# A change to a kernel

A Trainium2 kernel in raw Bass. Each change is traced through the code before it is run; then its result is given, and at the end why.

## The inputs

From the reference program:

~~~python
D_MODEL = 1024
BATCH = 1
SEQ = 1024
DEPTH = 1
HEAD_DIM = 64
BLOCK_Q = 128
NORM_EPS = 1e-6
NEG_INF = -1e30
ATTN_SCALE = HEAD_DIM ** -0.5
SWA_HEADS = 4
SWA_KV_HEADS = 2
SWA_GROUP = SWA_HEADS // SWA_KV_HEADS
SWA_WINDOW = 128
FOX_HEADS = 4
SB_HEADS = 4
DSA_HEADS = 4
IDX_HEADS = 4
IDX_DIM = 64
IDX_SCALE = IDX_DIM ** -0.5
DSA_TOPK_MAX = 256
T5_BUCKETS = 32
T5_MAX_DISTANCE = 128
T5_HEADS = SWA_HEADS + DSA_HEADS
N_BRANCHES = 4
BRANCH_WIDTH = 4 * HEAD_DIM
N_GROUPS = 4
EXPERTS_PER_GROUP = 8
N_EXPERTS = N_GROUPS * EXPERTS_PER_GROUP
EXPERT_FF = 512
TOP_K_IN_GROUP = 2
MOE_BLOCK = 128
IN_COLS = sum(IN_SPLITS)
kernel_name = 'hybrid_gated_swa_fox_stickbreak_dsa_hmoe'
_drawn_inputs = setup_inputs
def setup_inputs(seed: int = 0) -> dict:
    key = jax.random.key(seed)
    ks = jax.random.split(key, 17)
    f32 = jnp.float32
    nrm = lambda k, shp: jax.random.normal(k, shp, f32)
    return {
        'x': nrm(ks[0], (BATCH, SEQ, D_MODEL)),
        'norm_mix_g': 1.0 + 0.02 * nrm(ks[1], (DEPTH, D_MODEL)),
        'w_in': nrm(ks[2], (DEPTH, D_MODEL, IN_COLS)) * D_MODEL ** -0.5,
        'forget_bias': jax.random.uniform(ks[3], (DEPTH, FOX_HEADS), f32, 1.0, 5.0),
        'attn_sinks': 0.5 * nrm(ks[4], (DEPTH, SWA_HEADS)),
        'qk_gain': 1.0 + 0.02 * nrm(ks[5], (DEPTH, 3, 2, HEAD_DIM)),
        'w_branch': nrm(ks[6], (DEPTH, N_BRANCHES, BRANCH_WIDTH, D_MODEL)) * BRANCH_WIDTH ** -0.5,
        'w_out': nrm(ks[7], (DEPTH, D_MODEL, D_MODEL)) * D_MODEL ** -0.5,
        't5_table': 0.5 * nrm(ks[8], (T5_BUCKETS, T5_HEADS)),
        'norm_ffn_g': 1.0 + 0.02 * nrm(ks[9], (DEPTH, D_MODEL)),
        'w_router_group': nrm(ks[10], (DEPTH, D_MODEL, N_GROUPS)) * D_MODEL ** -0.5,
        'b_router_group': 0.01 * nrm(ks[11], (DEPTH, N_GROUPS)),
        'w_router_expert': nrm(ks[12], (DEPTH, D_MODEL, N_EXPERTS)) * D_MODEL ** -0.5,
        'b_router_expert': 0.01 * nrm(ks[13], (DEPTH, N_EXPERTS)),
        'w_expert_up': nrm(ks[14], (DEPTH, N_EXPERTS, D_MODEL, 2 * EXPERT_FF)) * D_MODEL ** -0.5,
        'w_expert_down': nrm(ks[15], (DEPTH, N_EXPERTS, EXPERT_FF, D_MODEL)) * EXPERT_FF ** -0.5,
    }
def setup_inputs(seed=0):
    import zlib
    import numpy as np
    out = dict(_drawn_inputs(seed))
    spreads = {}
    factors = {'attn_sinks': 200.0, 'qk_gain': 4.021, 'b_router_group': 10.437, 'b_router_expert': 3.004}
    for name, (base, spread) in spreads.items():
        noise = np.random.default_rng([zlib.crc32(name.encode()), seed]).standard_normal(out[name].shape)
        drawn = base * np.exp(spread * noise) if base else spread * noise
        out[name] = jnp.asarray(drawn.astype(out[name].dtype))
    for name, factor in factors.items():
        out[name] = (out[name] * factor).astype(out[name].dtype)
    return out
~~~

## The kernel

This version passes the check below. Parts that the changes do not touch are left out, as marked.

~~~python
from contextlib import ExitStack, contextmanager
import numpy as np
import concourse.bass as bass
from concourse import mybir
ALU = mybir.AluOpType
ACT = mybir.ActivationFunctionType
AX = mybir.AxisListType.X
F32 = mybir.dt.float32
FR = mybir.dt.float32r
BF16 = mybir.dt.bfloat16
I32 = mybir.dt.int32
U32 = mybir.dt.uint32
P = 128
D = 1024
T = 1024
KC = D // P
NT = T // P
HALF = 512
HD = 64
NH = 4
# ... lines 21 to 25 left out
QK_CHUNKS = 17
# ... lines 27 to 29 left out
V_ROW = V_HEADS * (HD + 1)
TOPK = 256
BAND = 2 * P
# ... lines 33 to 36 left out
GROUPS, PER_GROUP, EXPERTS, FF = 4, 8, 32, 512
MAX_BLOCKS = 48
SLOTS = (MAX_BLOCKS + 4) * P
PAIR, RING, RAW = 2, 4, 12
UP_PAIRS, DOWN_PAIRS = KC // PAIR, FF // P // PAIR
PAIRS = UP_PAIRS + DOWN_PAIRS
FOUND = 4
@contextmanager
def semaphores(nc):
    made = []
    def sem(name):
        made.append(nc.alloc_semaphore(name))
        return made[-1]
    yield sem
    nc.clear_and_free_semaphores(made)
    nc.all_engine_barrier()
def next_address(nc):
    return (nc.sbuf_base + 31) // 32 * 32
def multiply(pe, out, lhs, rhs, after_first=None):
    for k, ((a_hi, a_lo), (b_hi, b_lo)) in enumerate(zip(lhs, rhs)):
        pe.matmul(out, a_hi, b_hi, start=(k == 0), stop=False)
        pe.matmul(out, a_hi, b_lo, start=False, stop=False)
        last = pe.matmul(out, a_lo, b_hi, start=False, stop=(k == len(lhs) - 1))
        if k == 0 and after_first is not None:
            after_first()
    return last
# ... lines 63 to 66 left out
def build(nc, a, out):
    def dram(name, shape, dt=F32):
        return nc.dram_tensor(name, shape, dt, kind="Internal").ap()
    qkh = dram("qkh", (QK_CHUNKS * P, T))
    qkl = dram("qkl", (QK_CHUNKS * P, T))
    vtok = dram("vtok", (T, V_ROW))
    gatesT = dram("gatesT", (4 * KC, P, T))
    crow = dram("crow", (2, NH, 4, T))
    t5line = dram("t5line", (2, NH, T5_LINE))
    h2d = dram("h2d", (T, D))
    slots = dram("slots", (SLOTS, 2), I32)
    with ExitStack() as top:
# ... lines 79 to 84 stand in the diff
            sel_at = {i: sum(range(3, i + 1)) for i in range(2, NT)}
            late = mem.enter_context(ExitStack())
            with ExitStack() as early:
                hT = [early.enter_context(nc.sbuf_tensor(f"hT{n}", [P, KC, T], FR)) for n in ("_hi", "_lo")]
                stream = GateStream(nc, early, early.enter_context(semaphores(nc)))
                project(nc, a, ident, hT, stream, selm, sel_at, qkh, qkl, vtok)
                slots_qk = HeadSlots(nc, late, late.enter_context(semaphores(nc)))
# ... lines 92 to 101 stand in the diff
        sb = lambda n, s, d=F32: c.enter_context(nc.sbuf_tensor(n, s, d))
        self.raw = [sb(f"gs_raw{s}", [P, KC * P]) for s in range(3)]
# ... lines 104 to 109 stand in the diff
        self.w_low = sem("gs_w_low")
V_PIECES = 6
GATE_PIECE = V_PIECES + QK_CHUNKS
UNITS = [(i, h) for i in (7, 2, 6, 3, 5, 4) for h in range(NH)]
PICK_PAIRS = ((7, 2), (6, 3), (5, 4))
FIRST_UNIT_CHUNK = 5
EARLY_ROUNDS = (QK_CHUNKS - FIRST_UNIT_CHUNK - 2) + (QK_CHUNKS - FIRST_UNIT_CHUNK - 6)
def project(nc, a, ident, hT, stream, selm, sel_at, qkh, qkl, vtok):
# ... lines 118 to 121 left out
    with ExitStack() as c:
        sb = lambda n, s, d=F32: c.enter_context(nc.sbuf_tensor(n, s, d))
        sem = c.enter_context(semaphores(nc))
        raw, wh, wl = stream.raw, stream.wh, stream.wl
        w_loaded, w_high, w_low = stream.w_loaded, stream.w_high, stream.w_low
# ... lines 127 to 138 left out
        oh, ol = stream.out_parts
# ... lines 140 to 145 left out
        r = xt[0:2]
# ... lines 147 to 153 stand in the diff
        g_loaded = sem("pj_g_loaded")
# ... lines 155 to 174 left out
        rectified = sem("pj_rectified")
# ... lines 176 to 196 left out
        def _(sp):
# ... lines 198 to 201 left out
            def load(p):
                if p >= 3:
                    sp.wait_ge(w_low, p - 2)
                if p < 4:
                    src, n = a["w_v0"][p], 2 * HALF
                elif p < V_PIECES:
                    src, n = a["w_v1"][p - 4], 4 * V1
                elif p < GATE_PIECE:
                    src, n = a["w_qk"][p - V_PIECES], KC * P
                else:
                    src, n = a["w_gate"][p - GATE_PIECE], KC * P
                sp.dma_start(raw[p % 3][:, 0:n], src).then_inc(w_loaded[p % 3], 16)
            def store_v(n):
# ... lines 215 to 217 left out
                sp.dma_start(vtok[t * P:(t + 1) * P, f:f + w], v_stage[n % 2][:, 0:w]).then_inc(v_stored[n % 2], 16)
            def store(k):
                sp.wait_ge(o_low, k + 1)
# ... lines 221 to 229 stand in the diff
            load_x(3)
# ... lines 231 to 276 left out
            def low(p):
                pool.wait_ge(w_high, p + 1)
                hi, lo, src = parts_of(p)
                pool.tensor_tensor(lo, src, hi.bitcast(F32), ALU.subtract).then_inc(w_low, 1)
# ... lines 281 to 462 left out
        def _(pe):
            pe.wait_ge(consts, 6)
            def turn_x(t):
                pe.wait_ge(x_scaled, t + 1)
                if t >= 2:
                    pe.wait_ge(h_low, t - 1)
                for k in range(KC):
                    last = pe.transpose(pt[t % 2][:, k, :], xt[t % 3][:, k * P:(k + 1) * P], ident[:, :])
                last.then_inc(x_turned, 1)
# ... lines 472 to 513 left out
            def v_tile(n, halves, w, between={}):
# ... lines 515 to 519 left out
                for q in range(KC):
# ... lines 521 to 524 left out
                    last = pe.matmul(bank[:, 0:w], hT[1][:, q, rows], halves[0][:, q, :], start=False, stop=(q == KC - 1))
                    if q == KC - 1:
# ... lines 527 to 535 stand in the diff
            for n in range(NT, 2 * NT):
# ... lines 537 to 541 left out
            for k in range(2, QK_CHUNKS):
                first = (k - FIRST_UNIT_CHUNK) * 4
# ... lines 544 to 547 left out
                if normed(k - 1):
# ... lines 549 to 554 stand in the diff
        sem = c.enter_context(semaphores(nc))
# ... lines 556 to 569 left out
        go = [sb(f"sg_go{s}", [P, T]) for s in range(2)]
# ... lines 571 to 577 stand in the diff
        lines_made = sem("sg_lines_made")
# ... lines 579 to 591 left out
        gated = sem("sg_gated")
# ... lines 593 to 596 left out
        place = lambda k: (GATE_PIECE + k) % 3
        side = lambda k: (GATE_PIECE + k) % 2
# ... lines 599 to 601 left out
            def load(k):
                sp.wait_ge(w_low, GATE_PIECE + k - 2)
                sp.dma_start(raw[place(k)][:, :], a["w_gate"][k]).then_inc(w_loaded[place(k)], 16)
# ... lines 605 to 639 left out
            def low(k):
                pool.wait_ge(w_high, GATE_PIECE + k + 1)
                w2 = wh[side(k)][:, :, :].rearrange("p k n -> p (k n)")
                pool.tensor_tensor(wl[side(k)][:, :, :].rearrange("p k n -> p (k n)"), raw[place(k)][:, :],
                                   w2.bitcast(F32), ALU.subtract).then_inc(w_low, 1)
# ... lines 645 to 682 left out
        def _(act):
# ... lines 684 to 689 left out
            def high(k):
                act.wait_ge(w_loaded[place(k)], raw_count(k))
                act.wait_ge(gated, k * 2 - 2)
                act.activation(wh[side(k)][:, :, :], raw[place(k)][:, :].rearrange("p (k n) -> p k n", k=KC),
                               ACT.Copy).then_inc(w_high, 1)
            def sigmoid(k):
                for h in range(2):
# ... lines 697 to 703 stand in the diff
                if k + 2 < NG:
# ... lines 705 to 707 left out
        def _(dve):
# ... lines 709 to 732 left out
            for number, pair in enumerate(PICK_PAIRS):
# ... lines 734 to 757 left out
                if number == 1:
# ... lines 759 to 764 left out
                    for h in range(NH):
                        half = slice(h % 2 * BAND, (h % 2 + 1) * BAND)
                        dve.tensor_scalar(slots.t5[:, NH + h, :], tp[2 + h // 2][:, half], slots.far[:, h:h + 1], None,
                                          ALU.subtract).then_inc(tiles_made, 1)
                    dve.tensor_scalar(slots.sink_neg[:, :], slots.sink[:, :], -1.0, None, ALU.mult).then_inc(sink_done, 1)
            dve.wait_ge(picked, n)
            dve.wait_ge(tiles_made, 2 + NH)
# ... lines 772 to 784 stand in the diff
                    pe.wait_ge(table_set, 2)
# ... lines 786 to 796 left out
    def __init__(self, sem):
        self.sem, self.n = sem, 0
# ... lines 799 to 803 left out
KINDS = ("sb", "dsa", "swa", "fox")
# ... lines 805 to 817 left out
    def __init__(self, nc, c, sem):
        sb = lambda n, s, d=F32: c.enter_context(nc.sbuf_tensor(n, s, d, side="right"))
        self.parts = {n: [] for n in ("q", "kh", "kl", "qc")}
        self.shared, self.shared_at = [], []
        self.t5 = sb("at_t5", [P, 2 * NH, BAND])
        self.t5_at = nc.sbuf_top
        self.far = sb("at_far", [P, NH])
        self.sink = sb("at_sink", [P, NH])
        self.sink_neg = sb("at_sink_neg", [P, NH])
        self.identb = sb("at_identb", [P, P], BF16)
        self.causal = sb("at_causal", [P, P], BF16)
        self.strict = sb("at_strict", [P, P], BF16)
        self.loaded = [sem(f"at_qk_loaded{s}") for s in range(SLOTS_QK)]
        self.masks_done = sem("at_masks_done")
        self.zeroed = sem("at_zeroed")
        self.add(nc, c, (0, 1))
# ... lines 834 to 845 left out
def load_head(sp, slots, H, qkh, qkl, crow):
# ... lines 847 to 857 left out
    if kind == "fox":
        sp.dma_start(slots.qc[s][0:HD, :].bitcast(F32), q[0]).then_inc(slots.loaded[s], 16)
        sp.dma_start(slots.kl[s][0:HD, :].bitcast(F32), k[1]).then_inc(slots.loaded[s], 16)
        sp.dma_start(slots.qc[s][HD:HD + 4, :].bitcast(F32), crow[0, h]).then_inc(slots.loaded[s], 16)
        sp.dma_start(slots.kl[s][HD:HD + 4, :].bitcast(F32), crow[1, h]).then_inc(slots.loaded[s], 16)
# ... lines 863 to 869 stand in the diff
# ... lines 870 to 885 left out
    ORDER = [branch[kind] for kind in KINDS]
# ... lines 887 to 890 left out
    with ExitStack() as c:
        sb = lambda n, s, d=F32: c.enter_context(nc.sbuf_tensor(n, s, d))
        sem = c.enter_context(semaphores(nc))
# ... lines 894 to 899 left out
        keep_at, keep = [], []
# ... lines 901 to 928 left out
        ROW = 4 * T
# ... lines 930 to 936 left out
            def __init__(self, name, high_at, low_at):
                self.raw = over(f"{name}_raw", [P, T], low_at)
                self.high = over(f"{name}_high", [P, T], high_at, FR)
                self.low = over(f"{name}_low", [P, T], low_at, FR)
# ... lines 941 to 950 left out
# ... lines 951 to 956 stand in the diff
# ... lines 957 to 967 left out
        made = sem("at_made")
        o_low = sem("mg_o_low")
        g_loaded = [sem(f"mg_g_loaded{s}") for s in range(4)]
# ... lines 971 to 974 left out
        gated = sem("mg_gated")
# ... lines 976 to 982 left out
        scaled = sem("or_scaled")
# ... lines 984 to 1019 left out
        def o_parts(g):
            pair, half, _ = groups[g][2]
            H = 2 * pair
# ... lines 1023 to 1026 left out
        def _(sp):
# ... lines 1028 to 1087 left out
            for tile in range(NT):
# ... lines 1089 to 1091 left out
                    load_x(tile + 2)
# ... lines 1093 to 1104 stand in the diff
                pool.tensor_tensor(lo, raw, hi.bitcast(F32), ALU.subtract).then_inc(o_low, 1)
        @block.scalar
        def _(act):
# ... lines 1108 to 1200 left out
        def _(dve):
# ... lines 1202 to 1295 left out
            for n in range(NP):
# ... lines 1297 to 1306 left out
                dve.tensor_tensor(tmp[m % 2], s_ps[n % 2][:, :], gt[n % 4], ALU.mult).then_inc(gated, 1)
                dve.wait_ge(gated, n + 1)
# ... lines 1309 to 1317 stand in the diff
            wo_lo(4)
# ... lines 1319 to 1361 left out
        def _(pe):
# ... lines 1363 to 1508 left out
            turn_x2(LAST, KC // 2, KC, NT + 1)
# ... lines 1510 to 1528 stand in the diff
    src = view[e] if isinstance(e, int) else view[bass.ds(e, 1)].rearrange("a p k f -> p (a k) f")
    sp.dma_start(ring.raw[slot][:, :, :], src[:, k:k + PAIR, :]).then_inc(ring.w_loaded[slot], 16)
def split_high(act, ring, slot, r):
    act.activation(ring.wh[r][:, :, :], ring.raw[slot][:, :, :], ACT.Copy).then_inc(ring.w_high, 1)
# ... lines 1533 to 1535 left out
def route_and_experts(nc, a, ident, lg, eblk, pairs, slots, h2d, out, ring, landed):
    with ExitStack() as c:
        sb = lambda n, s, d=F32: c.enter_context(nc.sbuf_tensor(n, s, d))
        sem = c.enter_context(semaphores(nc))
# ... lines 1540 to 1544 left out
        goh = sb("rt_goh", [P, NT, GROUPS])
# ... lines 1546 to 1553 left out
        eoh = [sb(f"rt_eoh{k}", E8) for k in range(2)]
# ... lines 1555 to 1557 left out
        full = sb("rt_full", [P, 2, NT, EXPERTS], BF16)
        ones = sb("rt_ones", [P, P], BF16)
        before = sb("rt_before", [P, P], BF16)
        steps = sb("rt_steps", [P, NT])
# ... lines 1562 to 1564 left out
        base = sb("rt_base", [P, EXPERTS])
# ... lines 1566 to 1570 left out
        spot = sb("rt_spot", [P, P], BF16)
# ... lines 1572 to 1577 stand in the diff
        halfc = sb("rt_halfc", [1, MAX_BLOCKS // 2])
        evens = sb("rt_evens", [1, MAX_BLOCKS // 2])
        empty = sb("rt_empty", [P, SLOTS // P, 2], I32)
        FC = FF // P
        wh, wl = ring.wh, ring.wl
        w_loaded, w_high, w_low, used = ring.w_loaded, ring.w_high, ring.w_low, ring.used
        ids_x = [sb(f"ex_ids_x{s}", [P, 2], I32) for s in range(2)]
        ids_o = [sb(f"ex_ids_o{s}", [P, 2], I32) for s in range(2)]
        xg = [sb(f"ex_xg{s}", [P, D]) for s in range(2)]
        xa = [sb(f"ex_xa{s}", [P, D]) for s in range(2)]
        xh = [sb(f"ex_xh{s}", [P, KC, P], FR) for s in range(2)]
        xl = [sb(f"ex_xl{s}", [P, KC, P], FR) for s in range(2)]
        gl = sb("ex_gl", [P, FF])
        act_ = sb("ex_act", [P, FF])
        ah = sb("ex_ah", [P, FC, P], FR)
        al = sb("ex_al", [P, FC, P], FR)
        xp = c.enter_context(nc.psum_tensor("ex_xp", [P, KC, P], F32))
        gp = c.enter_context(nc.psum_tensor("ex_gp", [P, FF], F32))
        upp = c.enter_context(nc.psum_tensor("ex_upp", [P, FF], F32))
        ap_ = c.enter_context(nc.psum_tensor("ex_ap", [P, FC, P], F32))
        yp = c.enter_context(nc.psum_tensor("ex_yp", [P, D], F32))
# ... lines 1599 to 1601 left out
        slot = xa[1][:, 768:1024].rearrange("p (t e) -> p t e", t=NT)
        at_spot = [xa[0][:, k * HALF:(k + 1) * HALF].bitcast(BF16).rearrange("p (t s) -> p t s", t=NT) for k in range(2)]
        cmp = xa[1][:, 512:768].rearrange("p (e t) -> p e t", e=EXPERTS)
        ranks = yp[:, 0:NT * EXPERTS].rearrange("p (t e) -> p t e", t=NT)
# ... lines 1606 to 1608 left out
        zeroed = sem("rt_zeroed")
# ... lines 1610 to 1621 left out
        ids_o_loaded = [sem(f"ex_ids_o_loaded{s}") for s in range(2)]
        gathered = [sem(f"ex_gathered{s}") for s in range(2)]
        scattered = [sem(f"ex_scattered{s}") for s in range(2)]
# ... lines 1625 to 1631 left out
        a_turned = sem("ex_a_turned")
# ... lines 1633 to 1638 stand in the diff
        trips = lambda eng: eng.value_load(pairs[0:1, 0:1], min_val=EXPERTS // 2 - 1, max_val=MAX_BLOCKS // 2 - 1)
# ... lines 1640 to 1660 stand in the diff
                    if j == UP_PAIRS:
                        e = expert(b)
                    sp.wait_ge(w_low, position(b, j) - RAW + 1)
                    load_pair(sp, a, ring, place(s, j), e, j)
# ... lines 1665 to 1672 left out
        def _(dve):
# ... lines 1674 to 1676 left out
            def step(ins):
                done[0] += 1
                ins.then_inc(d, 1)
                dve.wait_ge(d, done[0])
# ... lines 1681 to 1683 left out
            QJ = [P, NT, GROUPS, PER_GROUP]
            g = lg[:, :, 0:GROUPS]
            e = lg[:, :, GROUPS:GROUPS + EXPERTS].rearrange("p t (q j) -> p t q j", q=GROUPS)
            def first_max(oh, scores, top, rank, work, k):
                step(dve.tensor_tensor(work, scores, bc(top, [P, NT, k]), ALU.is_equal))
                step(dve.tensor_tensor(work, work, rank.unsqueeze(1).to_broadcast([P, NT, k]), ALU.mult))
# ... lines 1690 to 1698 stand in the diff
            marks["group"] = done[0]
# ... lines 1700 to 1716 left out
            step(dve.tensor_tensor(cmp, count[:, :].unsqueeze(2).to_broadcast(S),
                                   steps[:, :].unsqueeze(1).to_broadcast(S), ALU.is_gt))
# ... lines 1719 to 1727 stand in the diff
                for k in range(2):
# ... lines 1729 to 1731 left out
            def number_tokens(b):
                dve.wait_ge(ids_summed, b + 1)
                dve.tensor_scalar(found[:, b:b + 1], ids_ps[:, b, 0:1], ids_ps[:, b, 1:2], float(T), ALU.add,
                                  ALU.add).then_inc(ids_ready, 1)
            def find_next(b):
                step(dve.tensor_scalar(shifted[:, :, :], posf[:, :, :], -float(b * P), None, ALU.add))
                dve.wait_ge(ids_ready, b)
                find(b, shifted)
# ... lines 1740 to 1745 stand in the diff
                                   evens[:, :], ALU.is_gt))
# ... lines 1747 to 1764 left out
            def low(b, s, j, skipped=0):
                dve.wait_ge(w_high, position(b, j) + 1 - skipped)
                split_low(dve, ring, place(s, j), place(s, j) % RING)
            def x_lo(b, s):
                dve.wait_ge(x_high, b + 1)
                dve.tensor_tensor(xl[s][:, :, :], xp[:, :, :], xh[s][:, :, :].bitcast(F32), ALU.subtract).then_inc(x_low, 1)
            def gate_up(b, last_up):
                dve.wait_ge(silu_done, b + 1)
                dve.wait_ge(used, last_up)
                dve.tensor_tensor(act_[:, :], upp[:, :], gl[:, :], ALU.mult).then_inc(act_made, 1)
            def a_lo(b):
                dve.wait_ge(a_high, b + 1)
                dve.tensor_tensor(al[:, :, :], ap_[:, :, :], ah[:, :, :].bitcast(F32), ALU.subtract).then_inc(a_low, 1)
            low_in_route(IN_ROUTE[0])
            low_in_route(IN_ROUTE[1])
            x_lo(0, 0)
            low_in_route(IN_ROUTE[2])
# ... lines 1782 to 1792 stand in the diff
            n = trips(dve)
# ... lines 1794 to 1805 left out
            low(n * 2, 0, 3)
# ... lines 1807 to 1815 stand in the diff
            def const(ins):
                ins.then_inc(consts, 1)
            F = dict(allow_small_or_imprecise_dtypes=True)
            const(pool.iota(rank4[:, :], pattern=[[-1, GROUPS]], base=GROUPS, channel_multiplier=0, **F))
# ... lines 1820 to 1840 stand in the diff
            pool.sem_inc(ring.w_loaded[0], 16)
            pool.sem_inc(ring.w_loaded[1], 16)
# ... lines 1843 to 1919 left out
        def _(act):
            act.sem_inc(ring.w_high, FIRST)
            act.preload_act_table_set("natural_log_exp_and_others")
            def high_in_route(p):
                act.wait_ge(ring.w_loaded[p], 16)
# ... lines 1925 to 1935 stand in the diff
                act.wait_ge(used, position(b, j) - RING + 1)
                split_high(act, ring, place(s, j), place(s, j) % RING)
            def loads(it, s):
                return it * 16 + 16 + 16 * s
            def x_hi(b, s):
                act.wait_ge(x_turned, b + 1)
                act.activation(xh[s][:, :, :], xp[:, :, :], ACT.Copy).then_inc(x_high, 1)
            def silu(b):
                act.wait_ge(g_made, b + 1)
                act.activation(gl[:, :], gp[:, :], ACT.Silu).then_inc(silu_done, 1)
            def a_hi(b):
                act.wait_ge(a_turned, b + 1)
                act.activation(ah[:, :, :], ap_[:, :, :], ACT.Copy).then_inc(a_high, 1)
            def scale(b, s, it, last_down):
                act.wait_ge(ids_o_loaded[s], it * 16 + 16)
                act.wait_ge(scattered[s], it * 16 + 16)
                act.wait_ge(used, last_down)
                act.activation(xa[s][:, :], yp[:, :], ACT.Copy, scale=ids_o[s][:, 1:2].bitcast(F32)).then_inc(scaled, 1)
# ... lines 1954 to 1974 left out
            high(n * 2, 0, 3, loads(n, 0))
# ... lines 1976 to 1989 stand in the diff
            flat = lambda ap: ap.rearrange("p t e -> p (t e)")
            pe.wait_ge(consts, CONSTS)
            pe.wait_ge(d, marks["full"])
# ... lines 1993 to 2003 left out
            def sum_ids(b):
                for k in range(2):
                    pe.wait_ge(d, marks["at_spot", b, k])
                    for t in range(NT):
                        last = pe.matmul(ids_ps[:, b, :], at_spot[k][:, t, :], number[:, t, :],
                                         start=(k == 0 and t == 0), stop=(k == 1 and t == NT - 1))
                last.then_inc(ids_summed, 1)
            sum_ids(0)
            pe.wait_ge(d, marks["ebcol"])
# ... lines 2013 to 2021 stand in the diff
                    pe.wait_ge(x_low, b)
                for k in range(KC):
                    last = pe.transpose(xp[:, k, :], xg[s][:, k * P:(k + 1) * P], ident[:, :])
                last.then_inc(x_turned, 1)
# ... lines 2026 to 2038 left out
            def up(b, s, first, r0, between=None):
# ... lines 2040 to 2042 left out
                for j in range(UP_PAIRS):
                    pe.wait_ge(w_low, first + j + 1)
# ... lines 2045 to 2062 stand in the diff
            pe.wait_ge(planned, 1)
            n = trips(pe)
            with pe.Fori(0, n) as it:
                for s in range(2):
                    b = it * 2 + s
                    up(b + 1, 1 - s, position(b, 0), place(s, 0), lambda j: turn_x(b + 2, s, it * 16 + 32) if j == 1 else None)
# ... lines 2069 to 2077 stand in the diff
    w = np.asarray(inputs["w_in"])[0]
    rows = lambda m: np.ascontiguousarray(m.reshape(-1, P, m.shape[-1]).transpose(1, 0, 2))
    zeros = lambda n: np.zeros((D, n), w.dtype)
    cols = [w[:, i_k:i_k + 64], w[:, f_g:f_g + 4], zeros(28), w[:, i_w:i_w + 4], zeros(28), w[:, i_q:i_q + 256],
# ... lines 2082 to 2132 left out
~~~

## The check

Each version is built for the chip and then run in the instruction-level simulator with its race detector on. The run must end, and the outputs must be finite and agree with the reference within bounds. A version can fail by a data race, a semaphore race, a deadlock, NaN or inf, wrong values, a read of memory that it has not written, or a refusal by the build. The simulator fills memory that was never written with NaN and refuses most reads of bytes that still belong to an earlier tile. The race detector takes semaphore waits and drains, with what follows from them, as order. Queue order serves between TensorE's matmuls and transposes, except in the row-tile case below; on another engine it does not order a compute instruction's write after an earlier compute instruction's read, whatever the distance. It also counts as data races, when nothing orders them, two engines on one PSUM bank and 32-partition quadrant, reads included; two matmuls from different row tiles of one tiling mode into one bank and quadrant; and two Pool instructions in which different Q7 cores both read or both write the same 16 partitions, the cores being counted from each operand's start partition. A wait on an engine's compute instruction covers its earlier compute instructions. Most reads of SBUF or PSUM bytes last written under another tensor's name are refused, padding included.

## Change 1, to the kernel above

~~~diff
--- before.py
+++ after.py
@@ -79,6 +79,7 @@
         ident = top.enter_context(nc.sbuf_tensor("ident", [P, P], F32))
         lg = top.enter_context(nc.sbuf_tensor("lg", [P, NT, 36], F32))
         sem = top.enter_context(semaphores(nc))
+        ring = WeightRing(nc, sem, next_address(nc))
         landed = [[sem(f"{name}_stored{s}") for s in range(2)] for name in ("x2", "h2")]
         with ExitStack() as mem:
             selm = mem.enter_context(nc.sbuf_tensor("selm", [P, sum(range(3, NT + 1)), P], F32))
@@ -92,10 +93,10 @@
                 select_and_gate(nc, a, hT, stream, slots_qk, selm, sel_at, qkh, qkl, gatesT, crow, t5line)
             oh_at = next_address(nc)
             oh, ol = [mem.enter_context(nc.sbuf_tensor(f"o{n}", [P, KC, T], FR)) for n in ("_hi", "_lo")]
-            mix(nc, a, ident, lg, slots_qk, selm, sel_at, oh_at, oh, ol, qkh, qkl, vtok, crow, gatesT, out, h2d, landed)
+            mix(nc, a, ident, lg, slots_qk, selm, sel_at, oh_at, oh, ol, qkh, qkl, vtok, crow, gatesT, out, h2d, landed, ring)
+        ring.add_parts(nc, top)
         eblk = top.enter_context(nc.sbuf_tensor("eblk", [1, MAX_BLOCKS + 2], I32))
         pairs = top.enter_context(nc.sbuf_tensor("pairs", [1, 1], I32))
-        ring = weight_ring(nc, top)
         route_and_experts(nc, a, ident, lg, eblk, pairs, slots, h2d, out, ring, landed)
 class GateStream:
     def __init__(self, nc, c, sem):
@@ -104,6 +105,7 @@
         self.wh = [sb(f"gs_wh{s}", [P, KC, P], FR) for s in range(2)]
         self.wl = [sb(f"gs_wl{s}", [P, KC, P], FR) for s in range(2)]
         self.out_parts = [sb(f"gs_out{part}", [P, T], FR) for part in ("_hi", "_lo")]
+        self.banks = [c.enter_context(nc.psum_tensor(f"gs_banks{s}", [P, KC, P], F32)) for s in range(2)]
         self.w_loaded = [sem(f"gs_w_loaded{s}") for s in range(3)]
         self.stored = sem("gs_stored")
         self.w_high = sem("gs_w_high")
@@ -147,7 +149,7 @@
         vh1 = iq[:, 0:2, :].rearrange("p a t -> p (a t)")[:, 0:KC * V1].rearrange("p (k n) -> p k n", k=KC)
         vl1 = iq[:, 2:4, :].rearrange("p a t -> p (a t)")[:, 0:KC * V1].rearrange("p (k n) -> p k n", k=KC)
         ps = [[c.enter_context(nc.psum_tensor(f"pj_ps{s}{h}", [P, HALF], F32)) for h in range(2)] for s in range(2)]
-        pt = [c.enter_context(nc.psum_tensor(f"pj_pt{s}", [P, KC, P], F32)) for s in range(2)]
+        pt = stream.banks
         si = pt[0][:, :, :].rearrange("p k n -> p (k n)")
         nps = [pt[1][:, 4 * h:4 * h + 4, :].rearrange("p k n -> p (k n)") for h in range(2)]
         x_loaded = [sem(f"pj_x_loaded{s}") for s in range(3)]
@@ -221,9 +223,9 @@
                 for o, t in zip(outs, (oh, ol)):
                     sp.dma_start(o[k], t[:, :].bitcast(F32)).then_inc(stored, 16)
             load_x(0)
+            sp.dma_start(g[:, :], a["norm_mix_g"].to_broadcast([P, D])).then_inc(g_loaded, 16)
+            load(0)
             load_x(1)
-            load(0)
-            sp.dma_start(g[:, :], a["norm_mix_g"].to_broadcast([P, D])).then_inc(g_loaded, 16)
             load_x(2)
             load(1)
             load(2)
@@ -527,9 +529,9 @@
                         last.then_inc(v_multiplied, 1)
                     if q in between:
                         turn_x(between[q])
-            for t in range(3):
-                turn_x(t)
-            turns = [{1: 3, 5: 4}, {1: 5, 5: 6}, {1: 7}]
+            turn_x(0)
+            turn_x(1)
+            turns = [{1: 2, 5: 3}, {1: 4, 5: 5}, {1: 6, 5: 7}]
             for n in range(NT):
                 v_tile(n, (vh, vl), HALF, turns[n] if n < len(turns) else {})
             pe.wait_ge(w_low, V_PIECES)
@@ -549,6 +551,13 @@
                     hooks[0][2] = lambda k=k: means(k - 1)
                 for h in range(2):
                     half(k, h, hooks[h])
+            pe.wait_ge(w_low, GATE_PIECE + 1)
+            pe.wait_ge(rectified, len(UNITS))
+            side = GATE_PIECE % 2
+            for h in range(2):
+                cols = slice(h * HALF, (h + 1) * HALF)
+                multiply(pe, si[:, cols], [(wh[side][:, q, :], wl[side][:, q, :]) for q in range(KC)],
+                         [(hT[0][:, q, cols], hT[1][:, q, cols]) for q in range(KC)])
 def select_and_gate(nc, a, hT, stream, slots, selm, sel_at, qkh, qkl, gatesT, crow, t5line):
     with ExitStack() as c:
         sb = lambda n, s, d=F32: c.enter_context(nc.sbuf_tensor(n, s, d))
@@ -571,7 +580,7 @@
         raw, wh, wl = stream.raw, stream.wh, stream.wl
         w_loaded, w_high, w_low = stream.w_loaded, stream.w_high, stream.w_low
         tp = [c.enter_context(nc.psum_tensor(f"sg_tp{s}", [P, HALF], F32)) for s in range(4)]
-        gp = [[c.enter_context(nc.psum_tensor(f"sg_gp{s}{h}", [P, HALF], F32)) for h in range(2)] for s in range(2)]
+        gp = [[stream.banks[s][:, 4 * h:4 * h + 4, :].rearrange("p k n -> p (k n)") for h in range(2)] for s in range(2)]
         fg_loaded = sem("sg_fg_loaded")
         small_loaded = sem("sg_small_loaded")
         table_set = sem("sg_table_set")
@@ -697,7 +706,7 @@
                     act.wait_ge(gated, k * 2 + h + 1)
                     if h == 0 and k >= 2:
                         act.wait_ge(g_stored[k % 2], 16 * (k // 2))
-                    act.activation(go[k % 2][:, h * HALF:(h + 1) * HALF], gp[k % 2][h][:, :],
+                    act.activation(go[k % 2][:, h * HALF:(h + 1) * HALF], gp[k % 2][h],
                                    ACT.Sigmoid).then_inc(sigmoided, 1)
             act.preload_act_table_set("sigmoid_and_others")
             for k in range(NG):
@@ -772,13 +781,16 @@
             dve.wait_ge(sink_done, 1)
         @block.tensor
         def _(pe):
+            pe.sem_inc(gated, 2)
             for k in range(NG):
                 pe.wait_ge(w_low, GATE_PIECE + k + 1)
                 for h in range(2):
+                    if k == 0:
+                        continue
                     if k >= 2:
                         pe.wait_ge(sigmoided, k * 2 + h - 3)
                     cols = slice(h * HALF, (h + 1) * HALF)
-                    multiply(pe, gp[k % 2][h][:, :], [(wh[side(k)][:, q, :], wl[side(k)][:, q, :]) for q in range(KC)],
+                    multiply(pe, gp[k % 2][h], [(wh[side(k)][:, q, :], wl[side(k)][:, q, :]) for q in range(KC)],
                              [(hT[0][:, q, cols], hT[1][:, q, cols]) for q in range(KC)]).then_inc(gated, 1)
                 if k == 0:
                     pe.wait_ge(small_loaded, 32)
@@ -863,7 +875,7 @@
 def loads_of(H):
     s = H % SLOTS_QK
     return 16 * sum(8 if HEADS[n][0] == "fox" else 6 for n in range(s, H + 1, SLOTS_QK))
-def mix(nc, a, ident, lg, slots, selm, sel_at, oh_at, oh, ol, qkh, qkl, vtok, crow, gatesT, out, h2d, landed):
+def mix(nc, a, ident, lg, slots, selm, sel_at, oh_at, oh, ol, qkh, qkl, vtok, crow, gatesT, out, h2d, landed, ring):
     kind_of = lambda u: HEADS[ATT_UNITS[u][0]][0]
     keys = lambda u: (near_blocks if kind_of(u) == "swa" else all_blocks)(ATT_UNITS[u][1])
     N = len(ATT_UNITS)
@@ -951,6 +963,8 @@
         wr = over("or_wr", [P, KC, P], oh_at + 7 * ROW)
         hT = [over(f"or_hT{s}", [P, KC, P], oh_at + (8 + s) * ROW) for s in range(2)]
         g = in_oh("or_g", 10)
+        assert ring.raw_at[IN_ROUTE[1]] + 2 * ROW <= oh_at
+        assert oh_at + 11 * ROW <= ring.raw_at[IN_ROUTE[2]] and ring.raw_at[IN_ROUTE[3]] + 2 * ROW <= oh_at + 2 * KC * ROW
         yp = [t_all[:, :, :, :].rearrange("p s b n -> p (s b n)"), o_all[:, :, :].rearrange("p s n -> p (s n)")]
         tp = s_ps[0]
         lp = [s_ps[1][:, s * HALF:s * HALF + P] for s in range(2)]
@@ -1093,12 +1107,15 @@
                 sp.dma_start(tiles(out)[tile], x2[s][:, :]).then_inc(x2_stored[s], 16)
                 sp.wait_ge(h2_made, tile + 1)
                 sp.dma_start(tiles(h2d)[tile], h2[s][:, :]).then_inc(h2_stored[s], 16)
+                if 1 <= tile <= len(IN_ROUTE):
+                    load_pair(sp, a, ring, IN_ROUTE[tile - 1], 0, tile - 1)
         @block.gpsimd
         def _(pool):
+            for s in range(2):
+                pool.memset(keep[s][:, T:T + 1], 1.0).then_inc(made, 1)
+            pool.wait_ge(made, 2)
             slots.zero(pool, (2, 3))
             pool.wait_ge(slots.zeroed, 8)
-            for s in range(2):
-                pool.memset(keep[s][:, T:T + 1], 1.0).then_inc(made, 1)
             for n in o_group.values():
                 after_group(pool, copied, n)
                 hi, lo, raw = o_parts(n)
@@ -1309,9 +1326,9 @@
                 if m:
                     dve.wait_ge(added, m)
                 dve.tensor_tensor(total, total, tmp[m % 2], ALU.add).then_inc(added, 1)
-                if j == 2 and 2 <= k + 1 < KC:
+                if j == 1 and 2 <= k + 1 < KC:
                     wb_lo(k + 1)
-                if j == 1 and k in (2, 4, 6):
+                if j == 2 and k in (2, 4, 6):
                     wo_lo(k // 2)
                 if j == 2 and k == KC - 1:
                     parts(0, 0, KC - 1)
@@ -1510,19 +1527,24 @@
             route(LAST, 0, KC // 2, NT)
             route(LAST, KC // 2, KC, NT + 1)
 class WeightRing:
-    def __init__(self, nc, c, sem):
-        sb = lambda n, s, d=F32: c.enter_context(nc.sbuf_tensor(n, s, d))
-        self.raw = [sb(f"ex_raw{g}", [P, PAIR, D]) for g in range(RAW)]
-        self.wh = [sb(f"ex_wh{r}", [P, PAIR, D], FR) for r in range(RING)]
-        self.wl = [sb(f"ex_wl{r}", [P, PAIR, D], FR) for r in range(RING)]
+    ORDER = (2, 3, 0, 1, 6, 7, 8, 9, 4, 5, 10, 11)
+    def __init__(self, nc, sem, base):
+        size = PAIR * D * 4
+        self.raw_at = {g: base + n * size for n, g in enumerate(self.ORDER)}
+        self.raw = [nc.alloc_sbuf_tensor_at(f"ex_raw{g}", [P, PAIR, D], F32, offset=self.raw_at[g]) for g in range(RAW)]
+        self.base, self.end = base, base + RAW * size
         self.w_loaded = [sem(f"ex_w_loaded{g}") for g in range(RAW)]
         self.w_high = sem("ex_w_high")
         self.w_low = sem("ex_w_low")
         self.used = sem("ex_used")
+    def add_parts(self, nc, c):
+        sb = lambda n, s, d=F32: c.enter_context(nc.sbuf_tensor(n, s, d))
+        assert next_address(nc) == self.base
+        sb("ex_raw_place", [P, (self.end - self.base) // 4])
+        self.wh = [sb(f"ex_wh{r}", [P, PAIR, D], FR) for r in range(RING)]
+        self.wl = [sb(f"ex_wl{r}", [P, PAIR, D], FR) for r in range(RING)]
 FIRST = 2
 IN_ROUTE = (2, 3, 4, 5)
-def weight_ring(nc, top):
-    return WeightRing(nc, top, top.enter_context(semaphores(nc)))
 def load_pair(sp, a, ring, slot, e, j):
     view = a["w_expert_up" if j < UP_PAIRS else "w_expert_down"].rearrange("e (k p) f -> e p k f", p=P)
     k = (j if j < UP_PAIRS else j - UP_PAIRS) * PAIR
@@ -1572,6 +1594,9 @@
         number = sb("rt_number", [P, NT, 2], BF16)
         bcol = sb("rt_bcol", [P, 1])
         stride = sb("rt_stride", [P, EXPERTS])
+        own = sb("rt_own", [P, 1])
+        first = sb("rt_first", [P, EXPERTS])
+        to_end = sb("rt_to_end", [P, EXPERTS])
         bcmp = sb("rt_bcmp", [P, EXPERTS])
         ebcol = sb("rt_ebcol", [P, 1])
         half = sb("rt_half", [1, 1])
@@ -1633,6 +1658,7 @@
         a_high = sem("ex_a_high")
         a_low = sem("ex_a_low")
         scaled = sem("ex_scaled")
+        last_made = sem("ex_last_made")
         nobody = sem("ex_nobody")
         block = c.enter_context(nc.Block())
         sv = slots.rearrange("(b p) a -> b p a", p=P)
@@ -1640,21 +1666,18 @@
         position = lambda b, j: (b + 1) * PAIRS + j
         place = lambda s, j: ((s + 1) % 2 * PAIRS + j) % RAW
         SKIPPED = UP_PAIRS
-        CONSTS = 14
+        CONSTS = 16
         marks = {}
         @block.sync
         def _(sp):
-            for j in IN_ROUTE:
-                load_pair(sp, a, ring, j, 0, j - FIRST)
             for j in range(UP_PAIRS, PAIRS):
                 load_pair(sp, a, ring, PAIRS + j, 0, j)
+            for j in range(UP_PAIRS):
+                load_pair(sp, a, ring, place(0, j), 1, j)
             sp.wait_ge(planned, 1)
             sp.wait_ge(gathered[0], 16)
             n = trips(sp)
             expert = lambda b: sp.value_load(eblk[0:1, bass.ds(b, 1)], min_val=0, max_val=EXPERTS - 1)
-            e = expert(1)
-            for j in range(UP_PAIRS):
-                load_pair(sp, a, ring, place(0, j), e, j)
             def step(b, s):
                 e = expert(b + 1)
                 for j in range(PAIRS):
@@ -1690,9 +1713,9 @@
                 step(dve.tensor_reduce(peak[:, :, :], work, AX, ALU.max))
                 step(dve.tensor_tensor(oh, work, bc(peak[:, :, :], [P, NT, k]), ALU.is_equal))
             def spread(k):
-                step(dve.tensor_tensor(full[:, k, :, :].rearrange("p t (j q) -> p t j q", q=GROUPS),
-                                       eoh[k][:, :, :].unsqueeze(3).to_broadcast([P, NT, PER_GROUP, GROUPS]),
-                                       goh[:, :, :].unsqueeze(2).to_broadcast([P, NT, PER_GROUP, GROUPS]), ALU.mult))
+                step(dve.tensor_tensor(full[:, k, :, :].rearrange("p t (q j) -> p t q j", q=GROUPS),
+                                       eoh[k][:, :, :].unsqueeze(2).to_broadcast(QJ),
+                                       goh[:, :, :].unsqueeze(3).to_broadcast(QJ), ALU.mult))
             dve.wait_ge(consts, 2)
             step(dve.tensor_reduce(m0[:, :, :], g, AX, ALU.max))
             step(dve.tensor_tensor(gs[:, :, :], g, bc(m0[:, :, :], G4), ALU.subtract))
@@ -1719,9 +1742,12 @@
             step(dve.tensor_reduce(nblk[:, :].unsqueeze(2), cmp, AX, ALU.add))
             step(dve.tensor_tensor_scan(bend[:, :], nblk[:, :], nblk[:, :], 0.0, ALU.add, ALU.max))
             step(dve.tensor_tensor(base[:, :], bend[:, :], nblk[:, :], ALU.subtract))
+            step(dve.scalar_tensor_tensor(base[:, :], base[:, :], float(P), to_end[:, :], ALU.mult, ALU.add))
             dve.wait_ge(ranked, 1)
-            step(dve.scalar_tensor_tensor(slot, base[:, :].unsqueeze(1).to_broadcast([P, NT, EXPERTS]), float(P), ranks,
-                                          ALU.mult, ALU.add))
+            E = [P, NT, EXPERTS]
+            step(dve.scalar_tensor_tensor(slot, ranks, P - 0.5, base[:, :].unsqueeze(1).to_broadcast(E), ALU.is_ge, ALU.mult))
+            step(dve.tensor_tensor(slot, slot, ranks, ALU.add))
+            step(dve.tensor_tensor(slot, slot, first[:, :].unsqueeze(1).to_broadcast(E), ALU.add))
             step(dve.tensor_tensor(prod, full[:, :, :, :], slot.unsqueeze(1).to_broadcast([P, 2, NT, EXPERTS]), ALU.mult))
             step(dve.tensor_reduce(posf[:, :, :].unsqueeze(3), prod, AX, ALU.add))
             def find(b, positions):
@@ -1740,6 +1766,7 @@
             find(0, posf)
             step(dve.scalar_tensor_tensor(bcmp[:, :], bend[:, :], bcol[:, 0:1], stride[:, :], ALU.is_le, ALU.mult))
             step(dve.tensor_reduce(ebcol[:, :], bcmp[:, :], AX, ALU.add))
+            step(dve.tensor_tensor(ebcol[:, :], ebcol[:, :], own[:, :], ALU.add))
             marks["ebcol"] = done[0]
             number_tokens(0)
             step(dve.tensor_tensor(halfc[:, :], bend[0:1, EXPERTS - 1:EXPERTS].to_broadcast([1, MAX_BLOCKS // 2]),
@@ -1782,11 +1809,11 @@
             find_next(2)
             low_in_route(IN_ROUTE[3])
             number_tokens(2)
+            find_next(3)
             x_lo(1, 1)
-            find_next(3)
-            number_tokens(3)
             low(0, 0, 0)
             gate_up(0, position(0, 0))
+            number_tokens(3)
             low(0, 0, 1)
             low(0, 0, 2)
             dve.wait_ge(planned, 1)
@@ -1807,9 +1834,9 @@
             a_lo(n * 2)
             low(n * 2, 0, 4)
             low(n * 2, 0, 5)
+            low(n * 2 + 1, 1, UP_PAIRS, SKIPPED)
             gate_up(n * 2 + 1, position(n * 2, UP_PAIRS))
-            for j in range(UP_PAIRS, PAIRS):
-                low(n * 2 + 1, 1, j, SKIPPED)
+            low(n * 2 + 1, 1, UP_PAIRS + 1, SKIPPED)
             a_lo(n * 2 + 1)
         @block.gpsimd
         def _(pool):
@@ -1820,21 +1847,24 @@
             const(pool.iota(rank8[:, :], pattern=[[-1, PER_GROUP]], base=PER_GROUP, channel_multiplier=0, **F))
             pool.memset(before[:, :], 1.0).then_inc(zeroed, 1)
             pool.iota(steps[:, :], pattern=[[P, NT]], base=0, channel_multiplier=0, **F).then_inc(zeroed, 1)
-            pool.memset(stride[:, :], float(PER_GROUP)).then_inc(zeroed, 1)
+            pool.memset(stride[:, :], 1.0).then_inc(zeroed, 1)
+            pool.iota(own[:, :], pattern=[[0, 1]], base=0, channel_multiplier=1, **F).then_inc(zeroed, 1)
             pool.memset(empty[:, :, :], T).then_inc(zeroed, 1)
-            pool.wait_ge(zeroed, 4)
+            pool.wait_ge(zeroed, 5)
             const(pool.affine_select(out=before[:, :], in_=before[:, :], compare_op=ALU.is_gt, fill=0.0, base=0,
                                      pattern=[[1, P]], channel_multiplier=-1))
             const(pool.memset(ones[:, :], 1.0))
-            const(pool.memset(steps[:, 0:1], -1.0))
-            const(pool.memset(stride[:, :].rearrange("p (j q) -> p j q", q=GROUPS)[:, 0:PER_GROUP - 1, GROUPS - 1],
-                              1.0 - PER_GROUP * (GROUPS - 1)))
+            const(pool.memset(steps[:, 0:1], 4.0 * T))
+            const(pool.affine_select(out=own[:, :], in_=own[:, :], compare_op=ALU.is_ge, fill=0.0, base=EXPERTS - 1,
+                                     pattern=[[0, 1]], channel_multiplier=-1))
+            const(pool.iota(first[:, :], pattern=[[P, EXPERTS]], base=0, channel_multiplier=0, **F))
+            const(pool.iota(to_end[:, :], pattern=[[-P, EXPERTS]], base=(EXPERTS - 1) * P, channel_multiplier=0, **F))
             const(pool.memset(stride[:, EXPERTS - 1:EXPERTS], 0.0))
             const(pool.iota(number[:, :, 0], pattern=[[0, NT]], base=-P, channel_multiplier=1, **F))
             const(pool.iota(number[:, :, 1], pattern=[[P, NT]], base=P - T, channel_multiplier=0, **F))
             const(pool.iota(spot[:, :], pattern=[[1, P]], base=0, channel_multiplier=0, **F))
-            const(pool.iota(bcol[:, :], pattern=[[0, 1]], base=0, channel_multiplier=1, **F))
-            const(pool.iota(evens[:, :], pattern=[[2, MAX_BLOCKS // 2]], base=0, channel_multiplier=0, **F))
+            const(pool.iota(bcol[:, :], pattern=[[0, 1]], base=-EXPERTS, channel_multiplier=1, **F))
+            const(pool.iota(evens[:, :], pattern=[[2, MAX_BLOCKS // 2]], base=-EXPERTS, channel_multiplier=0, **F))
             for q in range(2):
                 const(pool.iota(entry[:, q, :, 0], pattern=[[P, NT]], base=0, channel_multiplier=1))
             pool.dma_start(slots.rearrange("(p n) a -> p n a", p=P), empty[:, :, :]).then_inc(emptied, 16)
@@ -1925,11 +1955,11 @@
                 split_high(act, ring, p, p % RING)
             act.wait_ge(d, marks["group"])
             act.activation(gsc[:, :, :], gs[:, :, :], ACT.Exp).then_inc(e_done, 1)
-            high_in_route(IN_ROUTE[0])
+            for p in IN_ROUTE[:3]:
+                high_in_route(p)
             act.wait_ge(d, marks["ratio"])
             act.activation(rinv[:, :, :], ratio[:, :, :], ACT.Exp).then_inc(e_done, 1)
-            for p in IN_ROUTE[1:]:
-                high_in_route(p)
+            high_in_route(IN_ROUTE[3])
             act.preload_act_table_set("silu_and_others")
             def high(b, s, j, loads):
                 act.wait_ge(w_loaded[place(s, j)], loads)
@@ -1976,14 +2006,22 @@
             a_hi(n * 2)
             high(n * 2, 0, 4, loads(n, 0))
             high(n * 2, 0, 5, loads(n, 0))
+            def last_high(j):
+                act.wait_ge(w_loaded[place(1, j)], loads(n, 1))
+                act.wait_ge(used, position(n * 2, j - 1))
+                split_high(act, ring, place(1, j), place(1, j) % RING)
+            last_high(UP_PAIRS)
             silu(n * 2 + 1)
+            last_high(UP_PAIRS + 1)
+            a_hi(n * 2 + 1)
             scale(n * 2, 0, n, position(n * 2, PAIRS))
-            for j in range(UP_PAIRS, PAIRS):
-                act.wait_ge(w_loaded[place(1, j)], loads(n, 1))
-                act.wait_ge(used, position(n * 2, j))
-                split_high(act, ring, place(1, j), place(1, j) % RING)
-            a_hi(n * 2 + 1)
-            scale(n * 2 + 1, 1, n, position(n * 2 + 1, PAIRS) - SKIPPED)
+            act.wait_ge(ids_o_loaded[1], n * 16 + 16)
+            act.wait_ge(scattered[1], n * 16 + 16)
+            for h, bank in enumerate((gp, upp)):
+                act.wait_ge(last_made, h + 1)
+                last = act.activation(xa[1][:, h * HALF:(h + 1) * HALF], bank[:, :], ACT.Copy,
+                                      scale=ids_o[1][:, 1:2].bitcast(F32))
+            last.then_inc(scaled, 1)
         @block.tensor
         def _(pe):
             pe.sem_inc(ring.used, FIRST)
@@ -2013,9 +2051,13 @@
             pe.matmul(row, ebcol[:, :], ident[:, :], start=True, stop=True).then_inc(row_made, 1)
             sum_ids(1)
             def between(j):
+                if j == 0:
+                    sum_ids(2)
                 if j == 1:
                     turn_x(1, 1, 16)
-                    sum_ids(2)
+            def keep_busy(n):
+                for _ in range(n):
+                    pe.matmul(gp[:, :], ones[:, :], full[:, :, :, :].rearrange("p k t e -> p (k t e)"), start=True, stop=True)
             def turn_x(b, s, gathers):
                 pe.wait_ge(gathered[s], gathers)
                 if not isinstance(b, int) or b > 0:
@@ -2045,18 +2087,22 @@
                     products((r0 + j) % RING, (gp[:, :], upp[:, :]), (xh[s], xl[s]), j * PAIR, j, j == UP_PAIRS - 1, g_made)
                     if between is not None:
                         between(j)
-            def down(b, s, skipped=0):
+            def down(b, s, between=None):
                 pe.wait_ge(a_low, b + 1)
                 pe.wait_ge(scaled, b + 1)
                 for j in range(UP_PAIRS, PAIRS):
-                    pe.wait_ge(w_low, position(b, j) + 1 - skipped)
+                    pe.wait_ge(w_low, position(b, j) + 1)
                     products(place(s, j) % RING, (yp[:, 0:HALF], yp[:, HALF:D]), (ah, al), (j - UP_PAIRS) * PAIR, j, j == PAIRS - 1)
+                    if between is not None:
+                        between(j)
             def turn_a(b):
                 pe.wait_ge(act_made, b + 1)
                 for k in range(FC):
                     last = pe.transpose(ap_[:, k, :], act_[:, k * P:(k + 1) * P], ident[:, :])
                 last.then_inc(a_turned, 1)
+            keep_busy(6)
             turn_x(0, 0, 16)
+            keep_busy(5)
             up(0, 0, FIRST, FIRST, between)
             sum_ids(3)
             turn_a(0)
@@ -2069,9 +2115,19 @@
                     down(b, s)
                     turn_a(b + 1)
             up(n * 2 + 1, 1, position(n * 2, 0), place(0, 0))
-            down(n * 2, 0)
-            turn_a(n * 2 + 1)
-            down(n * 2 + 1, 1, SKIPPED)
+            down(n * 2, 0, lambda j: turn_a(n * 2 + 1) if j == UP_PAIRS else None)
+            pe.wait_ge(a_low, n * 2 + 2)
+            pe.wait_ge(w_low, position(n * 2 + 1, UP_PAIRS) + 1 - SKIPPED)
+            for h, bank in enumerate((gp[:, :], upp[:, :])):
+                cols = slice(h * HALF, (h + 1) * HALF)
+                for k in range(FC):
+                    if (h, k) == (0, PAIR):
+                        pe.wait_ge(w_low, position(n * 2 + 1, UP_PAIRS + 1) + 1 - SKIPPED)
+                    r = place(1, UP_PAIRS + k // PAIR) % RING
+                    pe.matmul(bank, ah[:, k, :], wh[r][:, k % PAIR, cols], start=(k == 0), stop=False)
+                    pe.matmul(bank, ah[:, k, :], wl[r][:, k % PAIR, cols], start=False, stop=False)
+                    last = pe.matmul(bank, al[:, k, :], wh[r][:, k % PAIR, cols], start=False, stop=(k == FC - 1))
+                last.then_inc(last_made, 1)
 def lay_out(inputs):
     offs = np.cumsum([0, 256, 128, 128, 256, 256, 256, 4, 256, 256, 256, 256, 64, 64, 256, 64, 4, 4096])
     (a_q, a_k, a_v, f_q, f_k, f_v, f_g, s_q, s_k, s_v, d_q, d_k, d_v, i_q, i_k, i_w, gates) = offs[:-1]
~~~

### Trace

1. Hunks in order.
- `build`: creates `ring` before `mem`, then `ring.add_parts` after it.
- `GateStream`: owns PSUM `banks`, two tensors of two banks each. `project` takes `pt` from them and `select_and_gate` takes `gp`.
- `project` SP: `g`, `load(0)` and `load_x(1)` reordered. PE: turns moved, and gate piece 0 multiplied at the end.
- `select_and_gate` PE: `sem_inc(gated, 2)` and skips k = 0.
- `mix`: asserts, four weight loads on SP, Pool memsets first, `wb_lo`/`wo_lo` swapped.
- `WeightRing`: raw slots at fixed addresses.
- `route_and_experts`: new consts `own`, `first`, `to_end`; new block numbering; natural expert order; early expert 1 loads; `keep_busy`; DVE and ACT reorderings.
- Tail: `turn_a` inside the last-but-one `down`, last `down` into `gp`/`upp`, and `last_made`.

2. Raw addresses. One slot is 2·1024·4 = 8192 bytes. `ORDER` puts raw2 at base, raw3 at +8192, raw4 at +65536 and raw5 at +73728. `selm` is 33·128·4 = 16896 bytes, so oh_at is about base + 16896. Raw3 ends at 16384, below that. oh_at + 11·4096 = 61952, below 65536. Raw5 ends at 81920, and oh/ol end at 82432. The three address conditions hold. Slots 2 and 3 lie over `selm`; slots 4 and 5 lie over the late rows of `ol`. Loads start only after `h2_made` reaches 2, in the output phase, while the merge instructions are largely left out. `add_parts` asserts the same base once `mem` is freed.

3. PSUM. `project` has ps 4 banks + banks 4 = 8; select has tp 4 + 4 = 8. Both fit.

4. Early gate product. GATE_PIECE = 6 + 17 = 23, side 1, and `side(0)` = 1: the same parts. `si[:, 0:512]` is `stream.banks[0][:, 0:4]`, exactly `gp[0][0]`. The wait `rectified >= 24` matches 24 `UNITS` if each gives one increment; the increment is left out. ACT in select shows no `high` before its loop, which fits pieces 23 and 24 being split in `project`. `gated` begins at 2, so k = 1 ends at 4 as before. The contexts end with a barrier between the product and the sigmoid read.

5. Turns. `turn_x(2)` now follows q = 1 of v tile 0 and needs `h_low >= 1`; `turn_x(3)` follows q = 5 and needs 2. Turns 0 and 1 supply both. Whether ACT splits piece 0 before handling x tile 2 is in omitted lines. All eight turns are issued once: 0, 1, then 2 to 7.

6. Mix. Pool's `made` still reaches 2 before the zeroing, and `zeroed` still waits for 8. The `wb_lo`/`wo_lo` swap depends on omitted ACT order; the printed lines show no cycle.

7. Constants. `zeroed`: before, steps, stride, own, empty = 5, and the wait is 5. `consts`: rank4, rank8, before, ones, steps, own, first, to_end, stride, two number, spot, bcol, evens, two entry = 16 = CONSTS.

8. Numbering. steps[0] = 4096, so nblk counts only extra blocks. For rank 128 of expert e, slot = (bend−nblk)·128 + (31−e)·128 + 128 + 128e = (32 + start)·128, the first row of its overflow block. For rank 5 it is 128e + 5. For blocks below 32, bcol is negative, the comparison gives 0 and `own` gives the block number. From 32 on, `own` is 0 and bend decides. evens = 2i − 32 is negative for i < 16, hence at least 16 pairs, matching min_val 15 after the subtraction. Block 1 is always expert 1, which justifies the unconditional load. `spread` shapes agree: [P, NT, 4, 8]. The new two-input operations each take at most one PSUM input, `ranks`.

9. `keep_busy`: `ones` [128,128] bf16 by `full` 2·8·32 = 512 columns, one bank. PE has waited for `marks["full"]` and all consts. Whether `row` or the counts share the `gp` bank is in omitted lines. `sum_ids(2)` at j = 0 precedes `number_tokens(2)`, then `find_next(3)`, `x_lo(1, 1)` and PE's later work; no cycle. `number_tokens(3)` follows `gate_up(0)`, and PE's `sum_ids(3)` needs only `up(0)`, so that closes as well.

10. Tail weight slots. With b = 2n, slots r for up pairs 0 to 3 are 2, 3, 0, 1, and for down pairs 4 and 5 they are 2 and 3. `last_high(4)` writes place(1,4)%4 = 0, last used by up pair 2, so `used >= position(2n, 3)` is exact. `last_high(5)` writes r = 1, last used by pair 3, and `position(2n, 4)` is exact. The DVE lows follow those highs. Final PE waits of position(2n, 6) + 1 and + 2 agree with the count of lows.

11. Tail progress. DVE does `low(4)`, which ACT can feed after `up(2n+1)`, then `gate_up`. PE is in `down(2n)` and reaches `turn_a(2n+1)`, waiting for `act_made`. `act_made` does not need down pair 5. No deadlock appears.

12. Tail operands: may `turn_a(n * 2 + 1)` run before `down(n * 2)` ends? `down` executes `products(... (ah, al), (j - UP_PAIRS) * PAIR ...)` for j = 4, then `between(4)`, that is `turn_a`, then `products` for j = 5, which reads `ah[:, 2:4, :]` and `al[:, 2:4, :]`. `turn_a` writes `ap_`, whose previous readers are done, since PE waited for `a_low >= 2n + 1`. It increments `a_turned`.
On ACT, `a_hi(n * 2 + 1)` waits for `a_turned >= 2n + 2` only, then writes all of `ah`. There is one `ah` and one `al`: `sb("ex_ah", [P, FC, P], FR)`. ACT's preceding waits are `used >= position(2n, 3)` and `position(2n, 4)`, silu's `g_made`, and weight loads. All are met before down pair 5. `scale(2n)`, which waits for `position(2n, 6)`, now comes after `a_hi`.
Earlier, `turn_a` followed the whole `down`, so the wait on `a_turned` covered both down pairs, as the main loop still does with `down(b, s)` then `turn_a(b + 1)`. Now the pair 5 matmuls come after the increment, and nothing orders ACT's write of `ah` after those reads. DVE's `a_lo(2n+1)` has the same gap on `al`, through `a_high` alone. The overview page of the Trainium skill states that engines run in parallel and synchronise only through semaphores.

13. Final drains. `gp` and `upp` are overwritten after `a_low >= 2n + 2`, which follows silu and gate_up. `last_made` 1 and 2 guard the two copies, each bank being finished before its copy. `xa[1]` is guarded by `scattered[1]`. These hold.

14. Weighing. Omitted lines leave some uncertainty for the turns and `keep_busy`. Step 12 rests wholly on printed lines and holds for every trip count. The reads of `ah` by down pair 5 and ACT's rewrite are unordered, and the detector should report this before output values are compared. The forecast is a data race on `ah`, with `al` alongside it.

Verdict before the run: it fails with a data race (chance of passing: 4 in 100).

### Result

The version failed with a data race.

~~~text
RaceCondition: Single-core race (core 0)
WRITE(ex_ah) without proper synchronization with prior op READ(ex_ah) which is PE instruction #8025, but this WRITE is only synchronized with PE instructions through #8020.
Prior Instruction I-12520 :  PE Matmult out=[dt.float32@ex_yp_set+512:[[1024, 128], [1, 512]]] in=[dt.float32r@ex_wl3_set+512:[[2048, 128], [1, 512]], dt.float32r@ex_ah_set+256:[[512, 128], [1, 128]]] start_tensor_calc=False stop_tensor_calc=False tile_size=(128, 128) tile_position=(0, 0) 
Current Instruction I-11972 : ACT Activation wait:S[ex_a_turned]>=R[Activation_tmp_11962] out=[dt.float32r@ex_ah_set:[[512, 128], [1, 512]]] in=[dt.float32@ex_ap_set:[[512, 128], [1, 512]], 0, 1, 0] func=ActivationFunctionType.Copy  update:S[ex_a_high]++1
~~~

## Trying a fix

Step 12 found it: PE #8025 is a pair 5 matmul of `down(n * 2)` reading `ex_ah_set+256`; ACT's `a_hi(n * 2 + 1)`, ordered by `ex_a_turned` only through #8020, rewrites `ah`. ACT must wait for pair 5's `used`; that keeps the early `turn_a` and covers `al` through `a_high`.

~~~diff
--- before.py
+++ after.py
@@ -2014,4 +2014,5 @@
             silu(n * 2 + 1)
             last_high(UP_PAIRS + 1)
+            act.wait_ge(used, position(n * 2, PAIRS))
             a_hi(n * 2 + 1)
             scale(n * 2, 0, n, position(n * 2, PAIRS))
~~~

`used` reaches `position(n * 2, PAIRS)` with pair 5 of `down(n * 2)`, the count `scale(n * 2)` already waits for, so both `ah` and `al` are rewritten after their last readers. No cycle: pair 5 needs only weights that ACT and DVE split earlier and `turn_a`, which needs `gate_up`, fed by the earlier silu. No increments or memory are added. The remaining risk is a hidden fault in the last drain or the new numbering, whose printed counts agree. Chance of passing: 88 in 100.

The patched version passed the check.

The pass confirms that one wait on `used` at `position(n * 2, PAIRS)` suffices for `ah` and, through `a_high`, for `al`; the patched version was not run on a chip. It cures the fault and keeps the early `turn_a`, but gives up the overlap of `a_hi(n * 2 + 1)` with down pair 5. The equal wait inside `scale(n * 2, ...)` now adds nothing. That pair 5 raises `used` to this count rests on the body of `products`, which is left out; the printed wait in `scale` and the pass agree with it. The try is too narrow where it says that pair 5 "needs only" weights and `turn_a`: `down(n * 2)` also waits on `a_low` and `scaled` before its first pair. Both come from work that DVE and ACT do earlier in their streams, so they add no cycle. The change's other hunks were not tested alone.

## Why change 1 failed

The deciding rule comes from the overview page of the Trainium skill: engines are ordered only by semaphores. Before the change the whole `down` preceded `turn_a`, so the wait on `a_turned` also covered the readers of `ah` and `al`. A chip could be harmed too: ACT can replace `ah` while pair 5 still needs the old block's values, giving wrong sums.

The trace in hindsight. The forecast was right, and by the real cause. Step 12 decided it: the message confirms the pair on `ah`. The gap it names on `al` is not in the message, but the code supports it, and the patched version closes both.

Step 9 is false where it says "PE's `sum_ids(3)` needs only `up(0)`": `sum_ids` also waits on `d` for `marks["at_spot", b, k]`, which `find_next(3)` sets through `find`, whose body is partly left out. That call precedes `gate_up(0)`, so no cycle follows.

Step 14 is false where it says "Step 12 rests wholly on printed lines": the reads of `ah` and `al` are made in `products`, whose body is left out. The call and the message support the read of `ah`. Step 6 is false where it says that `made` "still" reaches 2 before the zeroing: before the change those memsets came after it.

Steps 2, 4, 5, 6 and 9 leaned partly on left-out lines. The patched version keeps those changes and passes, which settles them for the check, not for a chip.

To carry over. When an instruction whose semaphore releases a writer is moved ahead of other work, list every operand that this work still reads, and check that something the next writer of each operand waits for comes after those reads, or that the writer has another buffer.
